# A change to a kernel

A Trainium2 kernel in raw Bass. Each change is traced through the code before it is run; then its result is given, and at the end why.

## The inputs

From the reference program:

~~~python
D_MODEL = 1024
BATCH = 1
SEQ = 512
DEPTH = 1
CTX_LEN = 256
GRID_W = 64
A_CHUNK = 2 * GRID_W
A_WIDTH = D_MODEL
A_GROUPS = 8
A_GROUP_DIM = A_WIDTH // A_GROUPS
GLA_HEADS = 4
GLA_DK = D_MODEL // 2
GLA_DV = D_MODEL
GLA_HEAD_K = GLA_DK // GLA_HEADS
GLA_HEAD_V = GLA_DV // GLA_HEADS
GLA_GATE_RANK = 16
GLA_TAU = 16.0
GLA_CHUNK = 64
N_EXPERTS = 16
N_EXPERT_GROUPS = 4
EXPERTS_PER_GROUP = N_EXPERTS // N_EXPERT_GROUPS
TOP_K = 2
D_EXPERT = 3 * D_MODEL // 2
MOE_BLOCK = 128
EPS = 1e-6
IN_SIZES = (2 * A_WIDTH, GLA_DK, GLA_DK, GLA_DV, GLA_DV, GLA_GATE_RANK, GLA_GATE_RANK, 2 * D_MODEL)
IN_COLS = sum(IN_SIZES)
DEPTH_2 = 2
N_MIXERS = 2
S5_GROUP = 16
S5_GROUPS = D_MODEL // S5_GROUP
S5_STATE = 64
N_HEADS = 16
HEAD_DIM = D_MODEL // N_HEADS
IDX_HEADS = 8
IDX_DIM = 64
TOPK_MAX = 256
Q_BLOCK = 128
ROPE_THETA = 10000.0
D_FF = ((8 * D_MODEL // 3 + 255) // 256) * 256
N_S5 = (DEPTH_2 + 1) // 2
N_DSA = DEPTH_2 // 2
_drawn_inputs = setup_inputs
def setup_inputs(seed=0):
    out = dict(first_inputs(seed))
    for name, value in second_inputs(seed + 1).items():
        if name != "x":
            out[name + "_2"] = value
    return out
def setup_inputs(seed=0):
    import zlib
    import numpy as np
    out = dict(_drawn_inputs(seed))
    spreads = {}
    factors = {'g_norm1': 4.681,
     'g_norm2': 2.763,
     'gla_norm_g': 8.0,
     'sgu_ln_g': 4.347,
     'sgu_ln_b': 8.0,
     'sgu_b': 8.0,
     'b_branch': 8.0,
     'g_final': 3.181,
     's5_lambda_re_2': 8.0,
     'dsa_q_norm_2': 8.0,
     'dsa_k_norm_2': 8.0,
     'norm_mix_2': 2.796}
    for name, (base, spread) in spreads.items():
        noise = np.random.default_rng([zlib.crc32(name.encode()), seed]).standard_normal(out[name].shape)
        drawn = base * np.exp(spread * noise) if base else spread * noise
        out[name] = jnp.asarray(drawn.astype(out[name].dtype))
    for name, factor in factors.items():
        out[name] = (out[name] * factor).astype(out[name].dtype)
    return out
~~~

## The kernel

This version passes the check below. Parts that the changes do not touch are left out, as marked.

~~~python
from contextlib import ExitStack
import numpy as np
import concourse.bass as bass
from concourse import mybir
F32 = mybir.dt.float32
F32R = mybir.dt.float32r
I32 = mybir.dt.int32
U32 = mybir.dt.uint32
ALU = mybir.AluOpType
ACT = mybir.ActivationFunctionType
AX = mybir.AxisListType
P = 128
D = 1024
KT = D // P
T = 512
TC = 256
TA = T + TC
NTX, NTC = T // P, TC // P
EPS = 1e-6
HEADS, HK, HV = 4, 128, 256
RANK = 16
GC = 64
NE, NG, EG = 16, 4, 4
FE = 1536
FET = FE // P
BLK = 128
NBLK = 2 * T // BLK + NE
FF = 2816
FFT = FF // P
# ... lines 30 to 33 left out
TOPK = 128
UNIT = P
CH = 16
MASKED, TAKEN = -1.0e30, -3.0e38
TURN = (6.28125, 0.0019350051879882812, 3.0199159795074593e-07)
KF = 1024
# ... lines 40 to 51 left out
def unit_table(stream, depth):
    at, table = 0, {}
# ... lines 54 to 63 left out
            ("dki", "col", 0, 1), ("wo", "col", 0, 8), ("gu1", "col", 0, 2 * FFT), ("down1", "col", 0, 8)]
UNITS_B, CHUNKS_B = unit_table(STREAM_B, DEPTH)
RING_PAGES = 8
# ... lines 67 to 72 stand in the diff
JOBS_A += [f"q{h}" for h in range(HEADS)]
JOBS_A += [f"v{n}{t}" for n in range(2) for t in range(NTX + NTC)]
def gla_steps():
# ... lines 76 to 137 left out
        return nc.dram_tensor(name, shape, F32, kind="Internal").ap()
# ... lines 139 to 141 left out
def layouts_more(g, io):
# ... lines 143 to 146 left out
    down = g["w_exp_down"][0].reshape(NE, 6, 2, P, D).transpose(0, 1, 3, 2, 4).reshape(NE, 6, P, CH * P)
# ... lines 148 to 164 left out
    half = np.pi / 2
# ... lines 166 to 180 left out
def products(pe, psum, phase):
    ring, used, jobs = phase["ring"], phase["weights_used"], phase["jobs"]
# ... lines 183 to 190 left out
    def unit(key, n):
        slot, at = reach(key, n)
        return slot[:, at, :]
    def wide(key, n):
        slot, at = reach(key, n)
        return slot[:, at:at + 4, :].rearrange("p a b -> p (a b)")
    def mm(o, lhsT, rhs, start, stop):
        ins = pe.matmul(o, lhsT, rhs, start=start, stop=stop)
        if chunk[1]:
            ins.then_inc(used, 1)
# ... lines 201 to 210 left out
        ps = opened(name)
        for kt in range(depth):
# ... lines 213 to 216 left out
        for kt in range(KT):
# ... lines 218 to 224 left out
def split_products(pe, psum, phase):
    parts, jobs, order, half = phase["parts"], phase["jobs"], phase["order"], [-1, False]
# ... lines 227 to 234 left out
        ins = pe.matmul(o, lhsT, rhs, start=start, stop=stop)
# ... lines 236 to 245 left out
    def by_columns(name, key, moving, depth=KT, split_before=None):
        ps = opened(name)
        for kt in range(depth):
# ... lines 249 to 251 left out
            high, low = moving(kt)
# ... lines 253 to 258 left out
        for kt in range(KT):
# ... lines 260 to 269 left out
def block_kernel(nc, io, out, scratch):
    with ExitStack() as ctx:
        def sb(name, shape, dt=F32):
# ... lines 273 to 288 stand in the diff
            n = int(np.prod(shape))
            of, base = (ring_pages, 0) if first < RING_PAGES else (arena, RING_PAGES)
            at = int((first - base) * KF)
            view = of[:, at:at + n]
            names = "abcde"[:len(shape)]
            if len(shape) == 1:
                return view
            return view.rearrange(f"p ({' '.join(names)}) -> p {' '.join(names)}",
                                  **{k: v for k, v in zip(names[1:], shape[1:])})
        ident = sb("ident", [P, P])
# ... lines 299 to 316 left out
        best1, best2, gscore, before = (sb(n, [P, NTX * NG]) for n in ("best1", "best2", "gscore", "before"))
        ghit = sb("ghit", [P, NTX, NG])
        rank = sb("rank", [P, NTX + 1, NE])
        nblk, ends = sb("nblk", [P, NE]), sb("ends", [P, NE])
        slotf = sb("slotf", [P, 2, NTX])
        planf = sb("planf", [1, 32])
# ... lines 323 to 326 left out
        plan = sb("plan", [1, 32], I32)
# ... lines 328 to 335 left out
        h1 = page(12, KT, TA)
        kk = page(18, HEADS, TA)
# ... lines 338 to 364 left out
        h2 = page(18, KT, T)
        tok = page(22, NTX, D)
        zero = page(42.75, D // 4)
# ... lines 368 to 374 stand in the diff
        bank_free = [sem(f"bank_free_{b}") for b in range(8)]
        s_const, s_cols, s_x, s_ctx, s_late = (sem(n) for n in ("s_const", "s_cols", "s_x", "s_ctx", "s_late"))
        dve_step, act_step, pool_step = sem("dve_step"), sem("act_step"), sem("pool_step")
        names = ("csilu_ready", "mod1_ready", "squares", "variance", "root", "normed1", "h1_ready", "lr_ready",
# ... lines 379 to 381 left out
                 "sgb_ready", "sga_ready", "zu_ready", "y_ready", "x1_ready",
                 "normed2", "h2_ready", "tok_ready", "logit_max", "logit_exp", "onehot", "plan_ready",
# ... lines 384 to 390 stand in the diff
                       bank_done=bank_done, bank_free=bank_free, jobs=JOBS, order=[0])
        def result(eng, name):
            eng.wait_ge(bank_done, JOBS[name] + 1)
            return psum[JOBS[name] % 8]
        def free(name):
# ... lines 396 to 406 stand in the diff
        bank_e = dict(g0=(0, 0), u0=(1, 0), g1=(2, 0), u1=(3, 0), g2=(4, 0), u2=(5, 0), h0=(6, 0), h1=(7, 0),
                      xa=(0, 1), xb=(1, 1), h2=(6, 1), d0=(2, 1), d1=(3, 1))
        uses_e = [sum(b == n for b, _ in bank_e.values()) for n in range(8)]
        weights_in_e = [sem(f"expert_weights_in_{r}") for r in range(RING_E)]
# ... lines 411 to 419 stand in the diff
        def result_e(eng, i, name):
            eng.wait_ge(bank_done_e, i * len(JE) + (2 + JE[name] + 1))
            return psum[bank_e[name][0]]
        hb = page(12, KT, T)
        sqb = [page(first, KT, T) for first in (16, 16, 24, 16, 20)]
        u_s = page(29, KT, S5T, S5C)
        u2 = page(16, S5G, S5C)
        xs = page(29, S5C + 1, 2, S5G)
# ... lines 428 to 435 left out
        ab8 = page(45.375, 2, 2, S5G)
# ... lines 437 to 447 left out
        parts = [[weight_parts[:, i, k] for k in range(2)] for i in range(2)]
        def hid(kt):
            half = hid_parts[kt // (FFT // 2)]
# ... lines 451 to 470 left out
        for n in ("sq_full",   "h_full", "x2_ready", "s5_in", "s5_u_made", "s5_u_out",
# ... lines 472 to 475 left out
                 "logits", "exped", "diag_ready", "pt_ready", "o_ready", "stored"):
            S["b_" + n] = sem("b_" + n)
# ... lines 478 to 484 stand in the diff
                       split_ready=split_ready)
        h_count = {1: KT, 2: 2 * KT, 3: 3 * KT, 4: 4 * KT}
        norm_of = [s for s in range(NR) if ROPED[s][2]]
        norm_index = {s: k for k, s in enumerate(norm_of)}
# ... lines 489 to 491 left out
        def weights_high_part(act, upto, done):
            for h in range(done[0], upto + 1):
# ... lines 494 to 498 left out
                src = ring_a[c % RING_A][:, h % 2 * HALF:(h % 2 + 1) * HALF, :]
                nc.scalar.activation(parts[h % 2][0], src, ACT.Copy).then_inc(weights_high, 1)
            done[0] = max(done[0], upto + 1)
        def weights_low_part(dve, upto, done):
            for h in range(done[0], upto + 1):
                c = CHUNKS_A + h // 2
                dve.wait_ge(weights_high, h + 1)
                src = ring_a[c % RING_A][:, h % 2 * HALF:(h % 2 + 1) * HALF, :]
# ... lines 507 to 520 left out
        def copied(eng, ins, done, count, name):
            ins.then_inc(done, 1)
            eng.wait_ge(done, count)
# ... lines 524 to 526 left out
        def _(sp):
            sp.dma_start(x, io["xt"].rearrange("k p t -> p k t")).then_inc(s_x, 16)
            sp.dma_start(ctxt, io["ct"].rearrange("k p t -> p k t")).then_inc(s_ctx, 16)
            for c in range(CHUNKS_A):
                if c >= RING_A:
                    sp.wait_ge(weights_used, c - RING_A + 1)
                sp.dma_start(ring_a[c % RING_A], io["wa_stream"][c].rearrange("p (u n) -> p u n", n=P)) \
                    .then_inc(weights_in[c % RING_A], 16)
            n_blocks = load_plan(sp)
# ... lines 536 to 551 stand in the diff
                    sp.dma_start(scratch["ud"].rearrange("(k g) h s c -> (g h) k (s c)", k=KT),
                                 u_s.rearrange("p k s c -> p k (s c)")).then_inc(S["b_s5_u_out"], 16)
                    sp.wait_ge(S["b_s5_u_out"], 16)
                    for s in range(S5T):
                        sp.dma_start(u2[16 * s:16 * s + 16, :, :], scratch["ud"][:, :, s, :].rearrange("g h c -> h g c")) \
                            .then_inc(S["b_u2_in"], 16)
                    for i in range(2):
                        sp.wait_ge(k_stored[i], 16 * (KT // 2 + (i == 0)))
                    sp.wait_ge(S["b_s_copied"], 2 * KT)
                    kflat = scratch["kd"].rearrange("g h k c -> h g (k c)")
                    mflat = mt.rearrange("p t g n -> p (t g) n")
                    for s in range(S5T):
                        lo = (1 + s) * S5H
                        sp.dma_start(mflat[16 * s:16 * s + 16], kflat[:, :, lo:lo + P]).then_inc(mt_in, 16)
                sp.wait_ge(weights_used, c - RING_A + 1)
                sp.dma_start(ring_a[c % RING_A], io["wb_stream"][c - CHUNKS_A].rearrange("p (u n) -> p u n", n=P)) \
                    .then_inc(weights_in[c % RING_A], 16)
            sp.wait_ge(S["b_x_ready"], 4 * KT)
            sp.dma_start(out.rearrange("k p t -> p k t"), x).then_inc(S["b_stored"], 16)
            sp.wait_ge(S["b_stored"], 16)
        @block.gpsimd
        def _(pool):
            for dst, src in ((ident[:], io["ident"]), (tri[:], io["tri"]),
# ... lines 575 to 577 left out
                pool.dma_start(dst, src).then_inc(s_const, 16)
# ... lines 579 to 595 left out
            steps = [1]
            def link(ins):
                steps[0] += 1
                ins.then_inc(pool_step, 1)
                pool.wait_ge(pool_step, steps[0])
# ... lines 601 to 606 left out
            pool.wait_ge(S["zeros_stored"], 16 * (2 * NBLK + 1))
# ... lines 608 to 615 left out
            pool.wait_ge(S["plan_ready"], 1)
            for n in range(S5G // 4):
                g = slice(4 * n, 4 * n + 4)
                tv = tmpc.rearrange("p (g k h) -> p g k h", g=4, h=S5H)
                c0, c1 = (cc[:, i, g, :].unsqueeze(2).to_broadcast([P, 4, S5T + 1, S5H]) for i in range(2))
                link(nc.gpsimd.tensor_tensor(cp[:, g], c0, powers(0, S5T + 1, 0, 4 * n, 4), ALU.mult))
                link(nc.gpsimd.tensor_tensor(tv, c1, powers(0, S5T + 1, 1, 4 * n, 4), ALU.mult))
                nc.gpsimd.tensor_tensor(cp[:, g], cp[:, g], tv, ALU.add).then_inc(S["b_cp_ready"], 1)
                pool.wait_ge(S["b_cp_ready"], n + 1)
            link(nc.gpsimd.memset(kzero, 0.0))
            pool.dma_start(scratch["kd"][:, :, 0:S5T, :].rearrange("g h k c -> h g (k c)"),
                           kzero[0:16].unsqueeze(1).to_broadcast([16, S5G, P])).then_inc(k_stored[0], 16)
            pool.wait_ge(S["moe_stored"], 1)
            for k in range(2):
                for t in range(NTX):
                    pool.indirect_dma_start(yg[:, k, t, :], None, scratch["ybuf"],
                                            bass.IndirectOffsetOnAxis(ap=slot[:, k * NTX + t:k * NTX + t + 1], axis=0)) \
                        .then_inc(S["moe_gathered"], 16)
# ... lines 634 to 641 left out
            for dst, src in ((cossin, io["cossin"]), (rope, io["rope"]), (half1, io["half1"])):
                pool.dma_start(dst, src).then_inc(S["b_rope_in"], 16)
# ... lines 644 to 657 left out
        def _(pe):
# ... lines 659 to 706 left out
            def keys_and_scores(i):
                d, m, is_x, _, _ = GLA[i]
                at = (0 if is_x else T) + m * P
# ... lines 710 to 721 left out
            for i, (d, m, is_x, cs, last) in enumerate(GLA):
                at = (0 if is_x else T) + m * P
# ... lines 724 to 811 left out
            ins.then_inc(bank_done, 1)
            n_blocks = load_plan(pe)
# ... lines 814 to 876 stand in the diff
            for j in range(KT):
                ps = opened(f"y{j}")
                for t in range(NTX):
                    ins = pe.transpose(ps[:, t * P:(t + 1) * P], yg[:, 0, t, j * P:(j + 1) * P], ident[:])
# ... lines 881 to 977 left out
            for s in range(NPAIR + VALUE_LAG):
# ... lines 979 to 987 left out
                if s >= VALUE_LAG:
# ... lines 989 to 998 left out
                    ins.then_inc(av_done if h % 2 else bank_done, 1)
# ... lines 1000 to 1016 left out
        def _(act):
            steps = [0]
            def link(ins):
                steps[0] += 1
                ins.then_inc(act_step, 1)
                act.wait_ge(act_step, steps[0])
# ... lines 1023 to 1033 left out
            for n in range(4):
                ps = result(act, f"modrow{n}")
                nc.scalar.activation(modrow[0:2, n, :], ps[0:2, :], ACT.Copy).then_inc(S["modrow_ready"], 1)
# ... lines 1037 to 1044 left out
            for name, a, b in (("lrx", 0, T), ("lrc", T, TA)):
                ps = result(act, name)
                nc.scalar.activation(lr[0:64, a:b], ps[0:64, 0:b - a], ACT.Copy).then_inc(S["lr_ready"], 1)
                act.wait_ge(S["lr_ready"], 1 + (a > 0))
                act.sem_inc(free(name), 1)
            for h in range(HEADS):
                for s, a, b in (("x", 0, T), ("c", T, TA)):
                    ps = result(act, f"k{s}{h}")
                    nc.scalar.activation(kk[:, h, a:b], ps[:, 0:b - a], ACT.Copy).then_inc(free(f"k{s}{h}"), 1)
            for d in range(2):
                act.wait_ge(S["z_ready"], d + 1)
                zf = la[d].rearrange("p a b -> p (a b)")
# ... lines 1057 to 1071 left out
                nc.scalar.activation(zf, zf, ACT.Exp, scale=1.0 / 16).then_inc(S["kexp_out"], 1)
            n_v = 0
            for n in range(2):
                for t in range(NTX + NTC):
                    ps = result(act, f"v{n}{t}")
                    nc.scalar.activation(vv[:, t, n * 512:(n + 1) * 512], ps[:], ACT.Copy).then_inc(S["v_ready"], 1)
# ... lines 1078 to 1082 left out
            def keys(i):
                d, m, is_x, _, _ = GLA[i]
                ps = result(act, f"kT{d}{is_x}{m}")
                nc.scalar.activation(kst[:, d, :], ps[:], ACT.Copy).then_inc(S["kst_ready"], 1)
# ... lines 1087 to 1089 left out
            for i, (d, m, is_x, cs, last) in enumerate(GLA):
                if i + 1 < len(GLA):
                    keys(i + 1)
                for c in cs:
                    if is_x:
                        if step[d] < 4:
                            if n_first == 0:
                                act.wait_ge(S["zeros_stored"], 16 * (2 * NBLK + 1))
# ... lines 1098 to 1109 left out
            for j in range(KT):
# ... lines 1111 to 1113 left out
                nc.scalar.activation(rtmp[:, j % 2, :], ps[:], ACT.Silu).then_inc(S["silu_r"], 1)
# ... lines 1115 to 1155 left out
            for t in range(NTX):
                for n in range(2):
                    ps = result(act, f"tok{t}{n}")
                    nc.scalar.activation(tok[:, t, n * 512:(n + 1) * 512], ps[:], ACT.Copy).then_inc(S["tok_ready"], 1)
# ... lines 1160 to 1192 stand in the diff
            def squared(n, wait, count):
                for kt in range(KT):
                    act.wait_ge(wait, count - KT + kt + 1)
                    nc.scalar.activation(sqb[n][:, kt, :], x[:, kt, :], ACT.Square).then_inc(S["b_sq_full"], 1)
                ps = result(act, f"sn{n}")
                copied(act, nc.scalar.activation(RS[:], ps[:], ACT.Sqrt, bias=eps[:], scale=1.0 / D), S["root"], 5 + n,
# ... lines 1199 to 1201 left out
            for t in range(KT):
                for i in range(2):
                    ps = result(act, f"qt{t}{i}").rearrange("p (g n) -> p g n", g=4)
                    q = qt[:, 4 * i:4 * i + 4, :, :]
                    nc.scalar.activation(q[:, :, 0, :], ps, ACT.Copy).then_inc(S["b_qt_ready"], 1)
# ... lines 1207 to 1238 left out
            def high_part(dst, src, ready, first):
                for kt in range(KT):
                    act.wait_ge(ready, first + kt + 1)
                    nc.scalar.activation(dst[:, kt, :], src[:, kt, :], ACT.Copy).then_inc(high_ready, 1)
# ... lines 1243 to 1253 left out
            def dense_act(n, n_sig):
                high_part(high_b, raw, S["b_h_full"], h_count[2 + 2 * n] - KT)
                for j in range(FFT):
# ... lines 1257 to 1265 left out
                    nc.scalar.activation(hid(j)[0], product[:, j % 3, :], ACT.Copy).then_inc(high_ready, 1)
# ... lines 1267 to 1301 left out
            for s in range(NPAIR + VALUE_LAG):
# ... lines 1303 to 1309 left out
                if TURN_LAG <= s < NPAIR + TURN_LAG:
# ... lines 1311 to 1313 left out
                    if k >= 2 and k % 2 == 1:
                        act.wait_ge(av_done, (k - 2) // 2 + 1)
                    copied(act, nc.scalar.activation(pT[:, k % 2, 0:(t + 1) * P], ps[:, 0:(t + 1) * P],
                                                     ACT.Copy), S["b_pt_ready"], k + 1, f"pt{k}")
                if s >= VALUE_LAG and (s - VALUE_LAG) % 2 == 1:
# ... lines 1319 to 1321 left out
                    act.wait_ge(av_done, k // 2 + 1)
                    copied(act, nc.scalar.activation(oT[:, h // 2, t * P:(t + 1) * P], psum[JB[name] % 8][:, 0:P],
                                                     ACT.Copy), S["b_o_ready"], k // 2 + 1, name)
                if s < NPAIR:
                    t, h = PAIRS[s]
                    if h == 1 and t < NTX - 1:
                        for i in range(IH):
                            ps = result(act, f"ix{t + 1}{i}")
                            if n_relu >= 2:
                                act.wait_ge(relu_used, n_relu - 1)
# ... lines 1332 to 1335 left out
            high_part(high_b, oT, S["b_o_ready"], NPAIR // 2 - KT)
            for j in range(KT):
                weights_high_part(act, ahead("wo", "wo", j), split_to)
            squared(4, S["b_x_ready"], 3 * KT)
            dense_act(1, n_sig)
# ... lines 1341 to 1349 stand in the diff
            for i, (name, a, b) in enumerate((("ssx", 0, T), ("ssc", T, TA))):
                ps = result(dve, name)
                nc.vector.tensor_scalar(rs1[:, a:b], ps[:, 0:b - a], 1.0 / D, EPS, ALU.mult, ALU.add) \
# ... lines 1353 to 1371 left out
            for c in range(2 * KT):
                kt, half = c // 2, modacc[:, c % 2 * 2 * D:(c % 2 + 1) * 2 * D]
# ... lines 1374 to 1400 left out
            for d in range(2):
                zf = la[d].rearrange("p a b -> p (a b)")
# ... lines 1403 to 1407 left out
                chunks = la[d].rearrange("p h (n t) -> p h n t", t=GC)
# ... lines 1409 to 1423 left out
                def keys_in():
                    nc.vector.tensor_tensor(kin[d], kk[:, :, 0:T], ebx, ALU.mult).then_inc(S["eb_used"], 1)
                    dve.wait_ge(S["eb_used"], 2 * d + 2)
                if d == 0:
                    keys_in()
                end = blast[:, d, :].rearrange("p (c o) -> p c o", o=1).to_broadcast([P, 48, GC])
# ... lines 1430 to 1437 stand in the diff
            step = [0, 0]
            n_state = [0, 0]
# ... lines 1440 to 1454 left out
            for i, (d, m, is_x, cs, last) in enumerate(GLA):
                if i + 1 < len(GLA):
                    masked_scores(i + 1)
                for n, c in enumerate(cs):
                    if is_x:
                        at = m * P + c * GC
# ... lines 1461 to 1612 left out
            nc.vector.tensor_scalar(rs2, ps[:], 1.0 / D, EPS, ALU.mult, ALU.add).then_inc(S["variance"], 1)
# ... lines 1614 to 1663 left out
            count = rank[:, NTX, :]
# ... lines 1665 to 1668 left out
            link(nc.vector.tensor_tensor_scan(ends[:], ones[:, 0:NE], nblk[:], 0.0, ALU.mult, ALU.add))
            link(nc.vector.tensor_tensor(nblk[:], ends[:], nblk[:], ALU.subtract))
            link(nc.vector.tensor_scalar(nblk[:], nblk[:], float(BLK), None, ALU.mult))
            link(nc.vector.tensor_tensor(rank[:, 0:NTX, :], rank[:, 0:NTX, :],
                                         nblk[:].unsqueeze(1).to_broadcast([P, NTX, NE]), ALU.add))
            for k in range(2):
# ... lines 1675 to 1697 stand in the diff
                link(nc.vector.tensor_scalar(yg[:, 0, t, :], yg[:, 0, t, :], tokw[:, 0, t:t + 1], None, ALU.mult))
                nc.vector.scalar_tensor_tensor(out=yg[:, 0, t, :], in0=yg[:, 1, t, :], scalar=tokw[:, 1, t:t + 1],
                                               in1=yg[:, 0, t, :], op0=ALU.mult, op1=ALU.add) \
                    .then_inc(S["moe_summed"], 1)
# ... lines 1702 to 1711 left out
            def normed(dst, kt, gain, done, count):
                nc.vector.scalar_tensor_tensor(out=dst[:, kt, :], in0=x[:, kt, :], scalar=gain, in1=RS[:],
                                               op0=ALU.mult, op1=ALU.mult).then_inc(done, 1)
                dve.wait_ge(done, count)
# ... lines 1716 to 1724 left out
            for t in range(KT):
# ... lines 1726 to 1728 left out
                if t >= 2:
                    dve.wait_ge(bank_done, JB[f"kk{t - 2}1"] + 1)
# ... lines 1731 to 1733 left out
                dve.wait_ge(S["b_qb_ready"], t + 1)
            dve.wait_ge(S["b_s_copied"], 2 * KT)
# ... lines 1736 to 1744 stand in the diff
            for t in range(KT):
                name = f"ys{t}"
# ... lines 1747 to 1787 left out
            def dense_dve(n, n_sig, n_x):
                normed_all(2 + 2 * n, "norm_ffn", KT * n, low_b)
                for j in range(FFT):
# ... lines 1791 to 1801 left out
                    nc.vector.tensor_tensor(hid(j)[1], product[:, j % 3, :], hid(j)[0].bitcast(F32),
                                            ALU.subtract).then_inc(split_ready, 1)
# ... lines 1804 to 1853 left out
            def index_scores(t):
                w = (t + 1) * P
                for i in range(IH):
# ... lines 1857 to 1865 left out
                    ins.then_inc(relu_used, 1)
                    dve.wait_ge(relu_used, n)
                dve.sem_inc(S["b_score_ready"], 1)
            rounds, first = TOPK // 8, 3
# ... lines 1870 to 1924 left out
def layouts(inputs):
    g = {k: np.asarray(v) for k, v in inputs.items()}
    io = {}
# ... lines 1928 to 1942 left out
    parts = [_columns(packed[n]) for n in packed] + [_columns(g["c"]), _columns(g["c_ctx"])]
    parts += [np.tile(g[n][0], 2)[:, None] for n in ("dsa_q_norm_2", "dsa_k_norm_2")]
# ... lines 1945 to 1970 left out
    io = {n[3:]: nc.dram_tensor(n, a.shape, mybir.dt.from_np(a.dtype), kind="ExternalInput").ap()
          for n, a in arrays.items()}
# ... lines 1973 to 1976 left out
~~~

## The check

Each version is built for the chip and then run in the instruction-level simulator with its race detector on. The run must end, and the outputs must be finite and agree with the reference within bounds. A version can fail by a data race, a semaphore race, a deadlock, NaN or inf, wrong values, a read of memory that it has not written, or a refusal by the build. The simulator fills memory that was never written with NaN and refuses most reads of bytes that still belong to an earlier tile. The race detector takes semaphore waits and drains, with what follows from them, as order. Queue order serves between TensorE's matmuls and transposes, except in the row-tile case below; on another engine it does not order a compute instruction's write after an earlier compute instruction's read, whatever the distance. It also counts as data races, when nothing orders them, two engines on one PSUM bank and 32-partition quadrant, reads included; two matmuls from different row tiles of one tiling mode into one bank and quadrant; and two Pool instructions in which different Q7 cores both read or both write the same 16 partitions, the cores being counted from each operand's start partition. A wait on an engine's compute instruction covers its earlier compute instructions. Most reads of SBUF or PSUM bytes last written under another tensor's name are refused, padding included.

## Change 1, to the kernel above

~~~diff
--- before.py
+++ after.py
@@ -67,6 +67,7 @@
 HALF = 8
 CHUNKS_E = 18
 RING_A, RING_E, RING_M = 4, 6, 3
+HIGH_E = 3
 JOBS_A = ["ssx", "ssc"] + [f"modrow{n}" for n in range(4)] + ["mod1", "lrx", "lrc"]
 JOBS_A += [f"k{s}{h}" for h in range(HEADS) for s in "xc"] + ["mod2"]
 JOBS_A += [f"la{s}{d}{h}" for d in range(2) for h in range(HEADS) for s in "xc"]
@@ -273,16 +274,23 @@
             return ctx.enter_context(nc.sbuf_tensor(name, shape, dt))
         def sem(name):
             return ctx.enter_context(nc.semaphore(name))
-        ring_pages = sb("ring_pages", [P, RING_PAGES * KF])
         def parts_page(name, first, *shape):
-            with nc.sbuf_tensor(name + "_below", [P, int((first - RING_PAGES) * KF)], F32):
+            if first == 0:
                 with nc.sbuf_tensor(name, [P] + list(shape), F32R) as t:
                     return t
+            with nc.sbuf_tensor(name + "_below", [P, int(first * KF)], F32):
+                with nc.sbuf_tensor(name, [P] + list(shape), F32R) as t:
+                    return t
+        ehigh = [parts_page(f"expert_high_{r}", 2 * r, CH * P) for r in range(HIGH_E)]
+        elow = [parts_page(f"expert_low_{r}", 29 + 2 * r, CH * P) for r in range(RING_E)]
+        xhigh, xlow = parts_page("expert_x_high", 13, KT, BLK), parts_page("expert_x_low", 14, KT, BLK)
+        hhigh, hlow = parts_page("expert_h_high", 15, FET, BLK), parts_page("expert_h_low", 16.5, FET, BLK)
         weight_parts = parts_page("weight_parts", 44.5, 2, 2, HALF, P)
         high_b, low_b = parts_page("high_b", 12, KT, T), parts_page("low_b", 16, KT, T)
         high_g = parts_page("high_g", 20, KT, T)
         low_p = parts_page("low_p", 38, KT, T)
         hid_parts = [parts_page(f"hidden_parts_{i}", 20 + 11 * i, 2, FFT // 2, T) for i in range(2)]
+        ring_pages = sb("ring_pages", [P, RING_PAGES * KF])
         arena = sb("arena", [P, (49 - RING_PAGES) * KF])
         psum = [ctx.enter_context(nc.psum_tensor(f"bank{b}", [P, 512], F32)) for b in range(8)]
         def page(first, *shape):
@@ -368,7 +376,7 @@
         modrow = page(33, 4, 512)
         ring_m = [page(23 + 2 * r, CH * P) for r in range(RING_M)]
         modacc = page(35, 4 * D)
-        ends_le = page(26, NBLK, NE)
+        ends_le = page(26, NBLK + 1, NE)
         weights_in = [sem(f"weights_in_{r}") for r in range(RING_A)]
         weights_used = sem("weights_used")
         bank_done = sem("bank_done")
@@ -384,7 +392,6 @@
                  "mod_used", "modrow_ready", "zeros_stored", "rows_stored", "slots_ready")
         S = {n: sem(n) for n in names}
         state_sem = [sem(f"state_ready_{d}") for d in range(2)]
-        kst_made, le_made = sem("kst_made"), sem("le_made")
         mod_in = [sem(f"mod_weights_in_{r}") for r in range(RING_M)]
         att_flat = att.rearrange("p a b -> p (a b)")
         phase_a = dict(ring=ring_a, weights_in=weights_in, weights_used=weights_used, units=UNITS,
@@ -396,11 +403,9 @@
             return bank_free[JOBS[name] % 8]
         ring_e = [page(29 + 2 * r, CH * P) for r in range(RING_E)]
         xrow = page(12, D)
-        xcol = page(13, KT, BLK)
-        hs = page(14, 3, 512)
-        hh = page(15.5, FE)
-        hcol = page(17, FET, BLK)
+        hs = page(18, 2, 512)
         yrow = page(19, D)
+        hh = page(41, 2, 512)
         yg = page(29, 2, NTX, D)
         jobs_e = ["g0", "u0", "g1", "u1", "h0", "g2", "u2", "h1", "xa", "xb", "h2", "d0", "d1"]
         JE = {n: i for i, n in enumerate(jobs_e)}
@@ -411,9 +416,11 @@
         weights_used_e = sem("expert_weights_used")
         bank_done_e = sem("expert_bank_done")
         bank_free_e = [sem(f"expert_bank_free_{b}") for b in range(8)]
-        for n in ("x_row_in", "x_turned", "sig_ready", "h_made", "h_turned", "y_copied", "y_stored", "moe_stored",
-                  "moe_dve_done", "moe_gathered", "moe_summed"):
+        weights_high_e, weights_split_e = sem("expert_weights_high"), sem("expert_weights_split")
+        for n in ("x_row_in", "turned_high", "turned_split", "sig_ready", "h_made", "y_copied", "y_stored",
+                  "moe_stored", "moe_dve_done", "moe_gathered", "moe_summed"):
             S[n] = sem(n)
+        turned_at = {n: i for i, n in enumerate(("h0", "h1", "xa", "xb", "h2"))}
         def load_plan(eng):
             eng.wait_ge(S["plan_ready"], 1)
             return eng.value_load(plan[0:1, 0:1], min_val=2 * T // BLK, max_val=NBLK)
@@ -478,7 +485,7 @@
         RS = rs_b
         mt_in = sem("b_mt_in")
         k_stored = [sem(f"b_k_stored_{i}") for i in range(2)]
-        av_done, relu_used, scan_part = sem("b_av_done"), sem("b_relu_used"), sem("b_scan_part")
+        av_done, relu_used = sem("b_av_done"), sem("b_relu_used")
         high_ready, split_ready, product_ready = sem("b_high_ready"), sem("b_split_ready"), sem("b_product_ready")
         weights_high, weights_split, split_used = sem("b_weights_high"), sem("b_weights_split"), sem("b_split_used")
         phase_b = dict(phase_a, parts=parts, weights_split=weights_split, split_used=split_used,
@@ -536,16 +543,27 @@
             sp.wait_ge(S["rows_stored"], 16 * 2 * NTX)
             sp.wait_ge(S["onehot"], 1)
             sp.dma_start(xrow, scratch["xbuf"][0:BLK, :]).then_inc(S["x_row_in"], 16)
+            def load_weights(c, e):
+                sp.dma_start(ring_e[c % RING_E], io["we_stream"][bass.ds(e, 1), c, :, :].rearrange("a p n -> (a p) n")) \
+                    .then_inc(weights_in_e[c % RING_E], 16)
+            sp.wait_ge(weights_used_e, 2 * RING_E)
+            e = sp.value_load(plan[0:1, 1:2], min_val=0, max_val=NE - 1)
+            for c in range(RING_E):
+                load_weights(c, e)
             with sp.Fori(0, n_blocks) as i:
                 e = sp.value_load(plan[0:1, bass.ds(i + 1, 1)], min_val=0, max_val=NE - 1)
-                for c in range(CHUNKS_E):
+                for c in range(RING_E, CHUNKS_E):
                     if c == 8:
-                        sp.wait_ge(S["x_turned"], i * 2 + 2)
+                        sp.wait_ge(S["turned_split"], i * 5 + 2)
                         sp.dma_start(xrow, scratch["xbuf"][bass.ds(i * BLK + BLK, BLK), :]).then_inc(S["x_row_in"], 16)
-                    sp.wait_ge(weights_used_e, i * CHUNKS_E + (c + 1))
-                    sp.dma_start(ring_e[c % RING_E],
-                                 io["we_stream"][bass.ds(e, 1), c, :, :].rearrange("a p n -> (a p) n")) \
-                        .then_inc(weights_in_e[c % RING_E], 16)
+                    sp.wait_ge(weights_used_e, i * 2 * CHUNKS_E + (2 * c + 3))
+                    load_weights(c, e)
+                e = sp.value_load(plan[0:1, bass.ds(i + 2, 1)], min_val=0, max_val=NE - 1)
+                for c in range(RING_E):
+                    sp.wait_ge(weights_used_e, i * 2 * CHUNKS_E + (2 * (CHUNKS_E + c) + 3))
+                    load_weights(c, e)
+            sp.wait_ge(S["moe_stored"], 1)
+            sp.wait_ge(S["moe_dve_done"], 1)
             for c in range(CHUNKS_A, CHUNKS_A + CHUNKS_B):
                 if c == CHUNKS_A + RING_A:
                     sp.wait_ge(S["b_s5_u_made"], KT)
@@ -814,63 +832,68 @@
             for b in range(8):
                 pe.wait_ge(bank_free[b], sum(n % 8 == b for n in JA.values()))
                 pe.sem_inc(bank_free_e[b], 1)
-            pe.sem_inc(weights_used_e, RING_E - 1)
-            def turn(ps, src, n):
+            pe.sem_inc(weights_used_e, 2 * RING_E)
+            def turn(ps, parts):
                 for q in range(4):
-                    ins = pe.transpose(ps[:, q * P:(q + 1) * P], src[:, (4 * n + q) * P:(4 * n + q + 1) * P], ident[:])
+                    ins = pe.transpose(ps[:, q * P:(q + 1) * P], parts[:, q * P:(q + 1) * P], ident[:])
                 ins.then_inc(bank_done_e, 1)
             pe.wait_ge(S["x_row_in"], 16)
             for n in range(2):
                 pe.wait_ge(bank_free_e[n], 1)
-                turn(psum[n], xrow, n)
+                turn(psum[n], xrow[:, n * 512:(n + 1) * 512])
             with pe.Fori(0, n_blocks) as i:
                 def opened_e(name):
                     bank, use = bank_e[name]
                     before = 1 if bank < 2 else 0
                     pe.wait_ge(bank_free_e[bank], i * uses_e[bank] + (before + use + 1))
                     return psum[bank]
-                def chunk_e(c):
-                    pe.wait_ge(weights_in_e[c % RING_E], i * (16 * CHUNKS_E // RING_E) + 16 * (c // RING_E + 1))
-                    return ring_e[c % RING_E]
-                def up_half(name, n, c0):
+                def three(o, high, low, w_high, w_low, start, stop, next_half):
+                    ins = pe.matmul(o, low, w_high, start=start, stop=False)
+                    if next_half:
+                        ins.then_inc(weights_used_e, 1)
+                    pe.matmul(o, high, w_high, start=False, stop=False)
+                    return pe.matmul(o, high, w_low, start=False, stop=stop)
+                def up_half(name, c0):
                     ps = opened_e(name)
                     for kt in range(KT):
+                        c = c0 + kt // 4
                         if kt % 4 == 0:
-                            slot_e = chunk_e(c0 + kt // 4)
-                        ins = pe.matmul(ps[:], xcol[:, kt, :], slot_e[:, (kt % 4) * 512:(kt % 4 + 1) * 512],
-                                        start=(kt == 0), stop=(kt == KT - 1))
-                        if kt % 4 == 0:
-                            ins.then_inc(weights_used_e, 1)
+                            pe.wait_ge(weights_split_e, i * CHUNKS_E + (c + 1))
+                        at = slice((kt % 4) * 512, (kt % 4 + 1) * 512)
+                        ins = three(ps[:], xhigh[:, kt, :], xlow[:, kt, :], ehigh[c % HIGH_E][:, at],
+                                    elow[c % RING_E][:, at], kt == 0, kt == KT - 1, kt % 2 == 0)
                     ins.then_inc(bank_done_e, 1)
                 def turn_h(n):
-                    pe.wait_ge(S["h_made"], i * 3 + (n + 1))
-                    turn(opened_e(f"h{n}"), hh, n)
-                pe.wait_ge(S["x_turned"], i * 2 + 2)
+                    pe.wait_ge(S["h_made"], i * 3 + (n + 4))
+                    turn(opened_e(f"h{n}"), hh[:, n % 2, :])
+                pe.wait_ge(S["turned_split"], i * 5 + 2)
                 for n in range(2):
-                    up_half(f"g{n}", n, 4 * n)
-                    up_half(f"u{n}", n, 4 * n + 2)
+                    up_half(f"g{n}", 4 * n)
+                    up_half(f"u{n}", 4 * n + 2)
                 turn_h(0)
-                up_half("g2", 2, 8)
-                up_half("u2", 2, 10)
+                up_half("g2", 8)
+                up_half("u2", 10)
                 turn_h(1)
                 pe.wait_ge(S["x_row_in"], i * 16 + 32)
-                turn(opened_e("xa"), xrow, 0)
-                turn(opened_e("xb"), xrow, 1)
-                turn_h(2)
+                turn(opened_e("xa"), xrow[:, 0:512])
+                turn(opened_e("xb"), xrow[:, 512:D])
                 down = [opened_e("d0"), opened_e("d1")]
                 for kt in range(FET):
+                    c = 12 + kt // 2
+                    if kt == 4:
+                        turn_h(2)
                     if kt % 4 == 0:
-                        pe.wait_ge(S["h_turned"], i * 3 + (kt // 4 + 1))
+                        pe.wait_ge(S["turned_split"], i * 5 + (2 + turned_at[f"h{kt // 4}"] + 1))
                     if kt % 2 == 0:
-                        slot_e = chunk_e(12 + kt // 2)
+                        pe.wait_ge(weights_split_e, i * CHUNKS_E + (c + 1))
                     for n in range(2):
-                        ins = pe.matmul(down[n][:], hcol[:, kt, :],
-                                        slot_e[:, (kt % 2) * D + n * 512:(kt % 2) * D + (n + 1) * 512],
-                                        start=(kt == 0), stop=(kt == FET - 1))
-                        if kt % 2 == 0 and n == 0:
-                            ins.then_inc(weights_used_e, 1)
+                        at = slice((kt % 2) * D + n * 512, (kt % 2) * D + (n + 1) * 512)
+                        ins = three(down[n][:], hhigh[:, kt, :], hlow[:, kt, :], ehigh[c % HIGH_E][:, at],
+                                    elow[c % RING_E][:, at], kt == 0, kt == FET - 1, n == 0)
                         if kt == FET - 1:
                             ins.then_inc(bank_done_e, 1)
+            pe.wait_ge(bank_done_e, n_blocks * len(JE) + 2)
+            pe.sem_inc(weights_used_e, 1)
             pe.wait_ge(S["moe_stored"], 1)
             pe.wait_ge(S["moe_dve_done"], 1)
             pe.wait_ge(S["moe_summed"], NTX)
@@ -1160,33 +1183,59 @@
                     act.wait_ge(S["tok_ready"], 2 * t + n + 1)
                     act.sem_inc(free(f"tok{t}{n}"), 1)
             n_blocks = load_plan(act)
-            def turned(name, dst, ps, done, count):
-                nc.scalar.activation(dst, ps, ACT.Copy).then_inc(done, 1)
-                act.wait_ge(done, count)
-                act.sem_inc(bank_free_e[bank_e[name][0]], 1)
+            def expert_high(c, half, used, landed):
+                if half == 0:
+                    act.wait_ge(weights_in_e[c % RING_E], landed)
+                act.wait_ge(weights_used_e, used)
+                at = slice(half * D, (half + 1) * D)
+                nc.scalar.activation(ehigh[c % HIGH_E][:, at], ring_e[c % RING_E][:, at], ACT.Copy) \
+                    .then_inc(weights_high_e, 1)
             for n in range(2):
                 act.wait_ge(bank_done_e, n + 1)
-                turned(f"x{'ab'[n]}", xcol[:, 4 * n:4 * n + 4, :].rearrange("p a b -> p (a b)"), psum[n][:],
-                       S["x_turned"], n + 1)
+                nc.scalar.activation(xhigh[:, 4 * n:4 * n + 4, :].rearrange("p a b -> p (a b)"), psum[n][:], ACT.Copy) \
+                    .then_inc(S["turned_high"], 1)
             act.sem_inc(S["y_stored"], 16)
+            for c in range(HIGH_E):
+                for half in range(2):
+                    expert_high(c, half, 2 * RING_E, 16)
             with act.Fori(0, n_blocks) as i:
-                for n in range(3):
+                def high(*chunks):
+                    for c in chunks:
+                        for half in range(2):
+                            expert_high(c % CHUNKS_E, half, i * 2 * CHUNKS_E + (2 * c + half + 8),
+                                        i * (16 * CHUNKS_E // RING_E) + 16 * (c // RING_E + 1))
+                def gate(n):
                     ps = result_e(act, i, f"g{n}")
-                    nc.scalar.activation(hs[:, n, :], ps[:], ACT.Silu).then_inc(S["sig_ready"], 1)
+                    act.wait_ge(S["h_made"], i * 3 + (n + 2 if n else 3))
+                    nc.scalar.activation(hs[:, n % 2, :], ps[:], ACT.Silu).then_inc(S["sig_ready"], 1)
                     act.wait_ge(S["sig_ready"], i * 3 + (n + 1))
                     act.sem_inc(bank_free_e[bank_e[f"g{n}"][0]], 1)
-                    if n:
-                        turned(f"h{n - 1}", hcol[:, 4 * n - 4:4 * n, :].rearrange("p a b -> p (a b)"),
-                               result_e(act, i, f"h{n - 1}")[:], S["h_turned"], i * 3 + n)
+                def turned_high(n):
+                    nc.scalar.activation(hhigh[:, 4 * n:4 * n + 4, :].rearrange("p a b -> p (a b)"),
+                                         result_e(act, i, f"h{n}")[:], ACT.Copy).then_inc(S["turned_high"], 1)
+                high(3, 4)
+                gate(0)
+                high(5, 6, 7, 8)
+                gate(1)
+                high(9, 10)
+                turned_high(0)
+                high(11, 12)
+                gate(2)
+                high(13, 14)
+                turned_high(1)
                 for n in range(2):
-                    turned(f"x{'ab'[n]}", xcol[:, 4 * n:4 * n + 4, :].rearrange("p a b -> p (a b)"),
-                           result_e(act, i, f"x{'ab'[n]}")[:], S["x_turned"], i * 2 + (3 + n))
-                turned("h2", hcol[:, 8:12, :].rearrange("p a b -> p (a b)"), result_e(act, i, "h2")[:],
-                       S["h_turned"], i * 3 + 3)
+                    nc.scalar.activation(xhigh[:, 4 * n:4 * n + 4, :].rearrange("p a b -> p (a b)"),
+                                         result_e(act, i, f"x{'ab'[n]}")[:], ACT.Copy) \
+                        .then_inc(S["turned_high"], 1)
+                high(15, 16)
+                turned_high(2)
+                high(17, 18, 19, 20)
                 act.wait_ge(S["y_stored"], i * 16 + 16)
                 for n in range(2):
-                    turned(f"d{n}", yrow[:, n * 512:(n + 1) * 512], result_e(act, i, f"d{n}")[:],
-                           S["y_copied"], i * 2 + (n + 1))
+                    nc.scalar.activation(yrow[:, n * 512:(n + 1) * 512], result_e(act, i, f"d{n}")[:], ACT.Copy) \
+                        .then_inc(S["y_copied"], 1)
+                    act.wait_ge(S["y_copied"], i * 2 + (n + 1))
+                    act.sem_inc(bank_free_e[bank_e[f"d{n}"][0]], 1)
                 act.dma_start(scratch["ybuf"][bass.ds(i * BLK, BLK), :], yrow).then_inc(S["y_stored"], 16)
             act.wait_ge(S["y_stored"], n_blocks * 16 + 16)
             act.sem_inc(S["moe_stored"], 1)
@@ -1341,9 +1390,11 @@
         @block.vector
         def _(dve):
             steps = [0]
-            def link(ins):
+            def part(ins):
                 steps[0] += 1
                 ins.then_inc(dve_step, 1)
+            def link(ins):
+                part(ins)
                 dve.wait_ge(dve_step, steps[0])
             link(nc.vector.memset(eps[:], EPS))
             dve.wait_ge(s_cols, 32)
@@ -1430,8 +1481,7 @@
                 ch = zf.rearrange("p (c t) -> p c t", t=GC)
                 nc.vector.tensor_tensor(ch, end, ch, ALU.subtract).then_inc(S["kexp_in"], 1)
                 dve.wait_ge(S["kexp_out"], d + 1)
-                nc.vector.tensor_tensor(zf, kk.rearrange("p a b -> p (a b)"), zf, ALU.mult).then_inc(kst_made, 1)
-                dve.wait_ge(kst_made, d + 1)
+                link(nc.vector.tensor_tensor(zf, kk.rearrange("p a b -> p (a b)"), zf, ALU.mult))
                 if d == 1:
                     keys_in()
                 dve.sem_inc(S["gla_in"], 1)
@@ -1675,23 +1725,61 @@
                 link(nc.vector.tensor_tensor(etmp[:], rank[:, 0:NTX, :], h16[k], ALU.mult))
                 link(nc.vector.tensor_reduce(slotf[:, k, :], etmp[:], AX.X, ALU.add))
             nc.vector.tensor_copy(slot[:], slotf[:].rearrange("p k t -> p (k t)")).then_inc(S["slots_ready"], 1)
-            for b in range(NBLK):
-                nc.vector.tensor_scalar(ends_le[0:1, b, :], ends[0:1, :], float(b) + 0.5, None, ALU.is_lt) \
-                    .then_inc(le_made, 1)
-            dve.wait_ge(le_made, NBLK)
-            link(nc.vector.tensor_reduce(planf[0:1, 1:1 + NBLK], ends_le[0:1, :, :], AX.X, ALU.add))
+            for b in range(NBLK + 1):
+                part(nc.vector.tensor_scalar(ends_le[0:1, b, :], ends[0:1, :], float(b) + 0.5, None, ALU.is_lt))
+            dve.wait_ge(dve_step, steps[0])
+            link(nc.vector.tensor_reduce(planf[0:1, 1:2 + NBLK], ends_le[0:1, :, :], AX.X, ALU.add))
             link(nc.vector.tensor_copy(planf[0:1, 0:1], ends[0:1, NE - 1:NE]))
-            link(nc.vector.tensor_scalar(planf[0:1, 1:1 + NBLK], planf[0:1, 1:1 + NBLK], NE - 1.0, None, ALU.min))
-            nc.vector.tensor_copy(plan[0:1, 0:1 + NBLK], planf[0:1, 0:1 + NBLK]).then_inc(S["plan_ready"], 1)
+            link(nc.vector.tensor_scalar(planf[0:1, 1:2 + NBLK], planf[0:1, 1:2 + NBLK], NE - 1.0, None, ALU.min))
+            nc.vector.tensor_copy(plan[0:1, 0:2 + NBLK], planf[0:1, 0:2 + NBLK]).then_inc(S["plan_ready"], 1)
             n_blocks = load_plan(dve)
+            dve.sem_inc(S["h_made"], 3)
+            def expert_low(c, made):
+                dve.wait_ge(weights_high_e, made)
+                nc.vector.tensor_tensor(elow[c % RING_E][:], ring_e[c % RING_E],
+                                        ehigh[c % HIGH_E][:].bitcast(F32), ALU.subtract).then_inc(weights_split_e, 1)
+            def turned_low(dst, high_part, ps, count, bank):
+                dve.wait_ge(S["turned_high"], count)
+                nc.vector.tensor_tensor(dst.rearrange("p a b -> p (a b)"), ps[:],
+                                        high_part.rearrange("p a b -> p (a b)").bitcast(F32), ALU.subtract) \
+                    .then_inc(S["turned_split"], 1)
+                dve.wait_ge(S["turned_split"], count)
+                dve.sem_inc(bank_free_e[bank], 1)
+            for n in range(2):
+                q = slice(4 * n, 4 * n + 4)
+                turned_low(xlow[:, q, :], xhigh[:, q, :], psum[n], n + 1, n)
+            for c in range(HIGH_E):
+                expert_low(c, 2 * c + 2)
             with dve.Fori(0, n_blocks) as i:
-                for n in range(3):
+                def low(*chunks):
+                    for c in chunks:
+                        expert_low(c % CHUNKS_E, i * 2 * CHUNKS_E + (2 * c + 2))
+                def made(n):
                     ps = result_e(dve, i, f"u{n}")
                     dve.wait_ge(S["sig_ready"], i * 3 + (n + 1))
-                    nc.vector.tensor_tensor(hh[:, n * 512:(n + 1) * 512], ps[:], hs[:, n, :], ALU.mult) \
-                        .then_inc(S["h_made"], 1)
-                    dve.wait_ge(S["h_made"], i * 3 + (n + 1))
+                    nc.vector.tensor_tensor(hh[:, n % 2, :], ps[:], hs[:, n % 2, :], ALU.mult).then_inc(S["h_made"], 1)
+                    dve.wait_ge(S["h_made"], i * 3 + (n + 4))
                     dve.sem_inc(bank_free_e[bank_e[f"u{n}"][0]], 1)
+                def h_low(n):
+                    q = slice(4 * n, 4 * n + 4)
+                    bank = bank_e[f"h{n}"][0]
+                    turned_low(hlow[:, q, :], hhigh[:, q, :], psum[bank], i * 5 + (2 + turned_at[f"h{n}"] + 1), bank)
+                low(3, 4, 5, 6)
+                made(0)
+                low(7, 8, 9, 10)
+                made(1)
+                low(11)
+                h_low(0)
+                low(12, 13, 14)
+                made(2)
+                h_low(1)
+                for n in range(2):
+                    q = slice(4 * n, 4 * n + 4)
+                    turned_low(xlow[:, q, :], xhigh[:, q, :], psum[n], i * 5 + (2 + turned_at[f"x{'ab'[n]}"] + 1), n)
+                low(15, 16)
+                h_low(2)
+                low(17, 18, 19, 20)
+            dve.wait_ge(weights_split_e, n_blocks * CHUNKS_E + HIGH_E)
             dve.sem_inc(S["moe_dve_done"], 1)
             dve.wait_ge(S["moe_gathered"], 16 * 2 * NTX)
             for t in range(NTX):
@@ -1736,9 +1824,9 @@
             link(nc.vector.memset(xs[:, 0, :, :], 0.0))
             ts = scaled
             for c in range(1, S5C - 1):
-                nc.vector.tensor_tensor(ts[:, 0], xs[:, c, :, :], ab8[:, 0], ALU.mult).then_inc(scan_part, 1)
-                nc.vector.tensor_tensor(ts[:, 1], xs[:, c, ::-1, :], ab8[:, 1], ALU.mult).then_inc(scan_part, 1)
-                dve.wait_ge(scan_part, 2 * c)
+                part(nc.vector.tensor_tensor(ts[:, 0], xs[:, c, :, :], ab8[:, 0], ALU.mult))
+                part(nc.vector.tensor_tensor(ts[:, 1], xs[:, c, ::-1, :], ab8[:, 1], ALU.mult))
+                dve.wait_ge(dve_step, steps[0])
                 link(nc.vector.tensor_tensor(xs[:, c + 1], xs[:, c + 1], ts[:, 0], ALU.add))
                 link(nc.vector.tensor_tensor(xs[:, c + 1], xs[:, c + 1], ts[:, 1], ALU.add))
             dve.sem_inc(S["b_scanned"], 1)
~~~

### Trace

1. The diff, hunk by hunk:
 - Adds `HIGH_E = 3`.
 - Moves `ring_pages` after the `parts_page` tensors. Adds F32R `ehigh` (pages 0-6), `elow` (29-41), `xhigh/xlow` (13, 14) and `hhigh/hlow` (15, 16.5).
 - `ends_le` gains one row.
 - Drops `kst_made`, `le_made` and `scan_part`, which become `part`/`link` on `dve_step`.
 - Moves `hs` (18) and `hh` (41).
 - Adds `weights_high_e`, `weights_split_e`, `turned_high` and `turned_split`.
 - SP preloads six chunks, then prefetches six of the next block inside each trip.
 - PE runs three matmuls per product.
 - ACT makes high parts.
 - DVE makes low parts and the longer plan.
 - The S5 scan uses `part`.

2. Placement. `_below` was `first - 8` pages above an 8-page `ring_pages`. It is now `first` pages from the same base, so addresses agree. `elow[r]` at 29+2r is exactly `ring_e[r]`. The subtract reads `ring_e` as the DMA wrote it and writes `elow` in place, so PE reads bytes last written as `elow`. `ehigh` is written by ACT as F32R before PE and DVE read it. `hs` 18-19, `yrow` 19-20, `hlow` 16.5-18 and `hh` 41-42 do not overlap one another. Page users in left-out lines cannot be judged.

3. Plan. NBLK = 1024/128+16 = 24. `ends_le` has 25 rows and `planf[1:26]` fits in 32. SP reads `i + 2` with i up to 23, which is index 25, and that is written. The `part` calls followed by `dve_step >= steps[0]` wait for every write. Closed.

4. Do the weight counts hold? PE starts at 12 and adds 2 per chunk, at the first matmul of each half. Slot reuse for chunk q needs 12+2(q-6)+3 = 2q+3, which is what SP waits for in both loops. `ehigh` reuse for chunk c, half h needs 2c+h+8, ACT's number. Block total: 12+36 = 48. Chunk 23 on SP and chunk 20 half 1 on ACT need 49. The next block's first matmul supplies it, and after the last block `pe.sem_inc(weights_used_e, 1)` does.

5. Could the loop lock? ACT `high(8)` needs 25, chunk 6 started. DVE has split 6 before `made(0)`. `high(12)` needs 33, chunk 10 started, and `low(9, 10)` precedes `made(1)`. `high(14)` needs 37, chunk 12 started, and `low(12)` follows `h_low(0)`, whose high part ACT has made. `high(16)` needs 41, chunk 14, kt = 4. That sits behind `turn_h(2)`, which needs `made(2)`, which needs `gate(2)`, already issued. Chunk 16 needs h2 split, and both engines reach it without needing chunk 16. `high(20)` needs 49 from the next block's g0, whose bank 0, x parts and chunk 18 split are ready without ACT's d0 copy. No cycle appears.

6. Activation hazards. `turned_split` runs h0, h1, xa, xb, h2 on both engines, targets i*5+3 to i*5+7. DVE frees each bank after its read, and ACT's read precedes it through `turned_high`. `gate(2)` overwrites `hs` slot 0 only at `h_made` i*3+4, when `made(0)` is complete. `made(2)` overwrites `hh` slot 0 after `h_low(0)`, which implies PE's `turn_h(0)` finished. `xhigh` is rewritten after xa's transposes, later than all up products on PE. These close.

7. Leaving the loop: who still touches pages 29-41? In the last trip SP still runs `for c in range(RING_E)` and loads slots 0 to 5 (chunks 18 to 23 of the count). For these loads ACT's `high(17, 18, 19, 20)` waits on slots 0, 1 and 2. Slots 3, 4 and 5 (pages 35-37, 37-39, 39-41) get a 16-increment on `weights_in_e`, and no further expert trip waits on it.

8. Next user of those pages: `yg = page(29, 2, NTX, D)`, 8192 floats, pages 29-37. Pool does `pool.wait_ge(S["moe_stored"], 1)` and at once gathers into `yg[:, k, t, :]`. For k = 1, t = 2 and 3 the destinations are pages 35 and 36, ring slot 3.

9. Does `moe_stored` imply slot 3's load has landed? ACT increments it after `act.wait_ge(S["y_stored"], n_blocks * 16 + 16)`. That covers the ybuf stores and ACT's earlier work, none of which waits on `weights_in_e[3]` for the prefetched chunk. SP's load is issued once `weights_used_e` reaches i*36+45, and here nothing waits for its landing before the gathers. The Trainium skill's DMA page says nothing orders DMAs across the engines and that only the full completion increment shows the data landed. SP's own waits on `moe_stored` and `moe_dve_done` come after the loop and do not help Pool. PE's closing wait concerns `bank_done_e`. So an SP write and a Pool gather write to the same bytes of pages 35-36 with no order.

10. A second pair: DVE's `expert_low` for chunks 18, 19 and 20 writes `elow` slots 0-2, pages 29-35. Its finish is announced by `weights_split_e` and `moe_dve_done`. Pool waits on neither, and ACT's path to `moe_stored` needs only DVE work up to chunk 17's split. The gathers into pages 29-34 are thus unordered with those DVE reads and writes as well. Previously the loop made no prefetch: every load was consumed by PE before the d0 and d1 results, so `moe_stored` was enough.

11. Remaining places: SP's reload of `ring_a` over `ehigh` waits for `moe_stored` and `moe_dve_done`. DVE's closing `weights_split_e` wait covers all `ehigh` accesses by ACT and DVE, and PE's matmuls precede the d copies. `kst_made` becomes a `link` with an equal wait. The scan's `part` pair is waited for before the adds.

12. Weighing: the pairs in steps 8 to 10 lack an ordering edge on every schedule, at the end of the expert loop. No earlier hang, uninitialised read or illegal operand was found in the printed lines. The forecast is a data race between the gathers into `yg` and the last trip's prefetch or its low-part writes.

Verdict before the run: it fails with a data race (chance of passing: 6 in 100).

### Result

The version failed with a data race.

~~~text
RaceCondition: Single-core race (core 0)
WRITE(arena) without proper synchronization with prior op WRITE(expert_low_0) which is DVE instruction #886, but this WRITE is only synchronized with DVE instructions through #885. The current op is SDMA packets on SWDGE queue 0 (qPoolDynamic) engines 0,1,2,3,4,5,6,7,8,9,10,11,12,13,14,15 (#89 on engine 0).
Prior Instruction I-13718 : DVE TensorTensor wait:S[expert_weights_high]>=R[DVE_tmp_13715] out=[dt.float32r@expert_low_0_set:[[2048, 128], [1, 2048]]] in=[dt.float32@arena_set+21504:[[41984, 128], [1, 2048]], dt.float32@expert_high_0_set:[[2048, 128], [1, 2048]]] op=AluOpType.subtract  update:S[expert_weights_split]++1
Current Instruction I-847 :  PL DMACopy out=[dt.float32@arena_set+21504:[[41984, 128], [1, 1024]]] in=[dt.float32@ybuf_set:[[1024, 3072], [1, 1024]], dt.int32@slot_set:[[8, 128], [1, 1]], R[Pool_last_index_845]] queue=qPoolDynamic mode=Copy oob_is_err=True cce_op=AluOpType.bypass single_packet=False ant_dge_precooked=False  update:S[moe_gathered]+=16
~~~

## Trying a fix

Step 10 found this fault: DVE I-13718 writes `expert_low_0`, Pool's gather I-847 the same bytes, and arena offset 21504 is 21 pages, so page 29. Steps 7 to 9 give its sibling. ACT's `moe_stored` must cover both, because Pool and SP wait there.

~~~diff
--- before.py
+++ after.py
@@ -1239,4 +1239,7 @@
                 act.dma_start(scratch["ybuf"][bass.ds(i * BLK, BLK), :], yrow).then_inc(S["y_stored"], 16)
             act.wait_ge(S["y_stored"], n_blocks * 16 + 16)
+            for r in range(HIGH_E, RING_E):
+                act.wait_ge(weights_in_e[r], n_blocks * (16 * CHUNKS_E // RING_E) + 16)
+            act.wait_ge(S["moe_dve_done"], 1)
             act.sem_inc(S["moe_stored"], 1)
             def squared(n, wait, count):
~~~

Each slot gets one preload and three loads per trip, so 48 per block plus 16 is its final count; ACT already waits that far for slots 0 to 2. `moe_dve_done` follows every split. Neither wait needs `moe_stored`: PE's closing increment supplies the last 49 before PE waits there, so no cycle arises. The remaining risk is a second fault in the later phases, which the first run never reached, such as a page user in left-out lines. Chance of passing: 84 in 100.

The patched version passed the check.

The pass confirms that both writers are ordered before the gathers. It was not run on a chip. The patch cures the fault, keeps the prefetch, and makes ACT wait for the last trip's splits and loads. Slots 4 and 5, pages 37 to 41, lie outside `yg`, so the gathers did not need the waits for them; `low_p` at page 38 does lie on those pages. The split wait and the slot waits were not run apart. "Must cover both" is too strong: SP already has `sp.wait_ge(S["moe_dve_done"], 1)`, and Pool, which lacked that order, could have waited for the splits and the loads itself.

## Why change 1 failed

The deciding rule comes from the stated check: two writes to the same bytes by different engines or by DMAs need a path of semaphore waits or drains. Before the change, the final down results alone gave one, because by then PE had used every weight load, and the loop made no low parts.

On a chip a late low-part write could overwrite gathered rows, since engines synchronise only through semaphores. Harm is possible, depending on timing.

The trace in hindsight. The forecast was right. Step 10 found the reported pair. Its words "the loop made no prefetch" are false for `xrow`: the old loop also loaded the next block's rows, though page 12 lies outside `yg`. The reading that DVE #885 is chunk 17's split and #886 chunk 18's fits step 10, but the message names no chunk.

The second race, in steps 7 to 9, was not reported in the failing run. The patched version closes it together with the first, and no run shows it alone.

The targets 2q + 3, 45 and 49 hold on a recount. Step 11's claim that `ring_a` lies over `ehigh` rests on left-out lines. The reported gather follows Pool's wait for `moe_stored`, so in the failing run ACT had already left the expert loop without a deadlock; the patched version ran to its end, with the waits added to ACT.

To carry over. When a loop gains a prefetch for its next trip, list the last trip's unused loads and the conversions made from them. For each later user of those pages, check that its wait covers both, not only the final results.
